# A change to a kernel

A Trainium2 kernel in Tile for eight cores. Each change is traced through the code before it is run; then its result is given, and at the end why.

## The reference

~~~python
import jax, jax.numpy as jnp
from jax import lax
import numpy as np
D_MODEL = 2048
BATCH = 1
SEQ = 256
DEPTH = 2
RET_HEADS = 8
RET_QK_DIM = D_MODEL // 16
RET_V_DIM = 2 * RET_QK_DIM
RET_QK_WIDTH = RET_HEADS * RET_QK_DIM
RET_V_WIDTH = RET_HEADS * RET_V_DIM
RET_CHUNK = 128
RET_ROT_BASE = 10000.0
SWA_HEAD_DIM = 64
SWA_Q_HEADS = D_MODEL // SWA_HEAD_DIM
SWA_KV_HEADS = 8
SWA_Q_WIDTH = SWA_Q_HEADS * SWA_HEAD_DIM
SWA_KV_WIDTH = SWA_KV_HEADS * SWA_HEAD_DIM
SWA_WINDOW = 128
SWA_BLOCK = 128
IN_SPLITS = (RET_QK_WIDTH, RET_QK_WIDTH, RET_V_WIDTH, RET_V_WIDTH,
             SWA_Q_WIDTH, SWA_KV_WIDTH, SWA_KV_WIDTH, SWA_Q_WIDTH,
             D_MODEL, D_MODEL)
IN_WIDTH = sum(IN_SPLITS)
EPS = 1e-6
kernel_name = "hybrid_retention_swa_sink_adaln"
def rms_norm(x, w):
    xf = x.astype(jnp.float32)
    y = xf * lax.rsqrt(jnp.mean(xf * xf, axis=-1, keepdims=True) + EPS)
    return (y * w.astype(jnp.float32)).astype(x.dtype)
def rotate(x, pos):
    half = x.shape[-1] // 2
    inv = 1.0 / (RET_ROT_BASE ** jnp.linspace(0.0, 1.0, half, dtype=jnp.float32))
    ang = pos[:, None] * inv[None, :]
    cos = jnp.cos(ang)[None, :, None, :]
    sin = jnp.sin(ang)[None, :, None, :]
    x1, x2 = x[..., :half], x[..., half:]
    return jnp.concatenate([x1 * cos - x2 * sin, x2 * cos + x1 * sin], axis=-1)
def retention(q, k, v):
    b, s, h, _ = q.shape
    nc = s // RET_CHUNK
    log_g = jnp.log1p(-jnp.exp2(-5.0 - jnp.arange(h, dtype=jnp.float32)))
    idx = jnp.arange(RET_CHUNK, dtype=jnp.float32)
    rel = idx[:, None] - idx[None, :]
    decay = jnp.where(rel >= 0, jnp.exp(log_g[:, None, None] * jnp.maximum(rel, 0.0)), 0.0)
    xi = jnp.exp(log_g[None, :] * (idx[:, None] + 1.0))[None, :, :, None]
    zeta = jnp.exp(log_g[None, :] * (RET_CHUNK - 1.0 - idx[:, None]))[None, :, :, None]
    g_chunk = jnp.exp(log_g * RET_CHUNK)[None, :, None, None]
    def to_chunks(t):
        return jnp.moveaxis(t.reshape(b, nc, RET_CHUNK, h, t.shape[-1]), 1, 0)
    def step(state, inp):
        qc, kc, vc = inp
        scores = jnp.einsum('bnhd,bmhd->bhnm', qc, kc) * decay
        inner = jnp.einsum('bhnm,bmhe->bnhe', scores, vc)
        cross = jnp.einsum('bnhd,bhde->bnhe', qc, state) * xi
        new_state = state * g_chunk + jnp.einsum('bmhd,bmhe->bhde', kc * zeta, vc)
        return new_state, inner + cross
    s0 = jnp.zeros((b, h, q.shape[-1], v.shape[-1]), jnp.float32)
    _, out = lax.scan(step, s0, (to_chunks(q), to_chunks(k), to_chunks(v)))
    return jnp.moveaxis(out, 0, 1).reshape(b, s, h, v.shape[-1])
def sliding_window_attention(q, k, v, sinks):
    b, s, hq, dh = q.shape
    hkv = k.shape[2]
    g = hq // hkv
    nb = s // SWA_BLOCK
    qb = q.reshape(b, nb, SWA_BLOCK, hkv, g, dh)
    def band(t):
        tb = t.reshape(b, nb, SWA_BLOCK, hkv, dh)
        prev = jnp.pad(tb, ((0, 0), (1, 0), (0, 0), (0, 0), (0, 0)))[:, :-1]
        return jnp.concatenate([prev, tb], axis=2)
    kb, vb = band(k), band(v)
    scores = jnp.einsum('bnqhgd,bnkhd->bnhgqk', qb, kb).astype(jnp.float32) * (dh ** -0.5)
    qi = jnp.arange(SWA_BLOCK)[:, None]
    ki = jnp.arange(2 * SWA_BLOCK)[None, :]
    dist = qi + SWA_BLOCK - ki
    in_window = (dist >= 0) & (dist < SWA_WINDOW)
    not_first = (jnp.arange(nb) > 0)[:, None, None]
    allowed = in_window[None] & (not_first | (ki >= SWA_BLOCK)[None])
    scores = jnp.where(allowed[None, :, None, None], scores, -jnp.inf)
    sink = sinks.astype(jnp.float32).reshape(hkv, g)[None, None, :, :, None, None]
    m = jnp.maximum(jnp.max(scores, axis=-1, keepdims=True), sink)
    p = jnp.exp(scores - m)
    probs = (p / (jnp.sum(p, axis=-1, keepdims=True) + jnp.exp(sink - m))).astype(v.dtype)
    out = jnp.einsum('bnhgqk,bnkhd->bnqhgd', probs, vb)
    return out.reshape(b, s, hq * dh)
def hybrid_layer(x, c_act, pos, norm_w, ada_w, ada_b, w_in, ret_gn_w, sinks, w_ret_o, w_swa_o, w_out):
    b, s, _ = x.shape
    shift, scale, gate = jnp.split(c_act @ ada_w + ada_b, 3, axis=-1)
    u = rms_norm(x, norm_w) * (1.0 + scale[:, None, :]) + shift[:, None, :]
    proj = u @ w_in
    offsets = []
    acc = 0
    for w in IN_SPLITS[:-1]:
        acc += w
        offsets.append(acc)
    rq, rk, rv, rg, sq, sk, sv, sg, mg_ret, mg_swa = jnp.split(proj, offsets, axis=-1)
    rq = rotate(rq.reshape(b, s, RET_HEADS, RET_QK_DIM).astype(jnp.float32), pos)
    rk = rotate(rk.reshape(b, s, RET_HEADS, RET_QK_DIM).astype(jnp.float32), pos) * (RET_QK_DIM ** -0.5)
    rv = rv.reshape(b, s, RET_HEADS, RET_V_DIM).astype(jnp.float32)
    r = retention(rq, rk, rv)
    mu = jnp.mean(r, axis=-1, keepdims=True)
    var = jnp.mean(jnp.square(r - mu), axis=-1, keepdims=True)
    r = ((r - mu) * lax.rsqrt(var + EPS)).reshape(b, s, RET_V_WIDTH)
    r = (r * ret_gn_w.astype(jnp.float32)).astype(x.dtype) * jax.nn.silu(rg)
    ret_y = r @ w_ret_o
    a = sliding_window_attention(sq.reshape(b, s, SWA_Q_HEADS, SWA_HEAD_DIM),
                                 sk.reshape(b, s, SWA_KV_HEADS, SWA_HEAD_DIM),
                                 sv.reshape(b, s, SWA_KV_HEADS, SWA_HEAD_DIM), sinks)
    swa_y = (a * jax.nn.silu(sg)) @ w_swa_o
    merged = jax.nn.sigmoid(mg_ret) * ret_y + jax.nn.sigmoid(mg_swa) * swa_y
    return x + gate[:, None, :] * (merged @ w_out)
def setup_float32(seed: int = 0) -> dict:
    key = jax.random.key(0)
    ks = jax.random.split(key, 14)
    d = D_MODEL
    f32 = jnp.float32
    nrm = lambda k, shape: jax.random.normal(k, shape, f32)
    return {
        "x": nrm(ks[0], (BATCH, SEQ, d)),
        "c": nrm(ks[1], (BATCH, d)),
        "norm_w": 1.0 + 0.02 * nrm(ks[2], (DEPTH, d)),
        "ada_w": nrm(ks[3], (DEPTH, d, 3 * d)) * (0.5 * d ** -0.5),
        "ada_b": 0.01 * nrm(ks[4], (DEPTH, 3 * d)),
        "w_in": nrm(ks[5], (DEPTH, d, IN_WIDTH)) * (d ** -0.5),
        "ret_gn_w": 1.0 + 0.02 * nrm(ks[6], (DEPTH, RET_V_WIDTH)),
        "attn_sinks": nrm(ks[7], (DEPTH, SWA_Q_HEADS)),
        "w_ret_o": nrm(ks[8], (DEPTH, RET_V_WIDTH, d)) * (RET_V_WIDTH ** -0.5),
        "w_swa_o": nrm(ks[9], (DEPTH, SWA_Q_WIDTH, d)) * (SWA_Q_WIDTH ** -0.5),
        "w_out": nrm(ks[10], (DEPTH, d, d)) * (d ** -0.5),
        "final_norm_w": 1.0 + 0.02 * nrm(ks[11], (d,)),
    }
def reference_float32(x, c, norm_w, ada_w, ada_b, w_in, ret_gn_w, attn_sinks, w_ret_o, w_swa_o, w_out, final_norm_w):
    c_act = jax.nn.silu(c)
    pos = jnp.arange(x.shape[1], dtype=jnp.float32)
    h = x
    for l in range(DEPTH):
        h = hybrid_layer(h, c_act, pos, norm_w[l], ada_w[l], ada_b[l], w_in[l], ret_gn_w[l],
                         attn_sinks[l], w_ret_o[l], w_swa_o[l], w_out[l])
    return rms_norm(h, final_norm_w)
_drawn_inputs = setup_float32
def setup_float32(seed=0):
    import zlib
    import numpy as np
    out = dict(_drawn_inputs(seed))
    spreads = {}
    factors = {'norm_w': 8.0, 'ada_b': 7.167, 'ret_gn_w': 8.0, 'attn_sinks': 8.0, 'final_norm_w': 2.909}
    for name, (base, spread) in spreads.items():
        noise = np.random.default_rng([zlib.crc32(name.encode()), seed]).standard_normal(out[name].shape)
        drawn = base * np.exp(spread * noise) if base else spread * noise
        out[name] = __import__('jax').numpy.asarray(drawn.astype(out[name].dtype))
    for name, factor in factors.items():
        out[name] = (out[name] * factor).astype(out[name].dtype)
    return out
def setup_inputs():
    return {k: jnp.asarray(v).astype(jnp.bfloat16) for k, v in setup_float32(0).items()}
def reference(**inputs):
    out = reference_float32(**{k: v.astype(jnp.float32) for k, v in inputs.items()})
    return jax.tree.map(lambda v: v.astype(jnp.bfloat16), out)
~~~

## The kernel

This version passes the check below. Parts that the changes do not touch are left out, as marked.

~~~python
import numpy as np
import concourse.bass as bass
from concourse import mybir
from concourse.replica_groups import get_cc_xor_peer_info
BF = mybir.dt.bfloat16
HF = mybir.dt.float16
F32 = mybir.dt.float32
ALU = mybir.AluOpType
ACT = mybir.ActivationFunctionType
AX = mybir.AxisListType
D = 2048
EPS = 1e-6
WINDOW = 4
def input_shard_spec():
    return {}
def _tables():
    half = 64
    inv = 1.0 / (10000.0 ** np.linspace(0.0, 1.0, half, dtype=np.float32).astype(np.float64))
    pos = np.arange(256, dtype=np.float64)
    ang = inv[:, None] * pos[None, :]
    cos = np.concatenate([np.cos(ang), np.cos(ang)], 0).astype(np.float32)
    sin = np.concatenate([np.sin(ang), -np.sin(ang)], 0).astype(np.float32)
    rot = np.concatenate([cos[:64], sin[:64]], 1)
    h = np.arange(8, dtype=np.float64)
    log_g = np.log1p(-np.exp2(-5.0 - h))
    par = np.stack([1 - h % 2, h % 2, log_g], 1).astype(np.float32)
    return rot, par
def kernel(tc, ins, outs):
    nc = tc.nc
    PS = bass.MemoryType.PSUM
# ... lines 31 to 38 left out
    with (
        tc.tile_pool(name="wt", bufs=1) as wp,
        tc.tile_pool(name="cst", bufs=1) as cp,
        tc.tile_pool(name="xch", bufs=1) as xp_,
        tc.tile_pool(name="wk", bufs=2) as kp,
        tc.tile_pool(name="vp", bufs=1) as vp,
        tc.tile_pool(name="psP", bufs=3, space=PS) as psP,
        tc.tile_pool(name="psA", bufs=4, space=PS) as psA,
        tc.tile_pool(name="psM", bufs=1, space=PS) as psM,
    ):
        hist = []
        hold = {}
        def load(dst, src):
            i = nc.sync.dma_start(out=dst, in_=src)
            if len(hist) >= WINDOW:
                tc.add_manual_dep(
                    i.ins, hist[-WINDOW].ins.name,
                    mybir.DependencyInfo(mybir.DependencyClass.Sync, mybir.DependencyReason.DATA),
                    reason="load window")
            hist.append(i)
        def load_cols(dst, mat, col0, width, kper=None, order=None):
            v = mat.rearrange("(k p) n -> p k n", p=128)
            if kper is None:
                kper = max(1, min(16, 1024 // width))
            for k0 in order or range(0, 16, kper):
                load(dst[:, k0:k0 + kper, :], v[:, k0:k0 + kper, bass.ds(sp * width + col0, width)])
        rows = cp.tile([64, 128], BF, name="rows")
        nc.vector.memset(rows[:], 0.0)
        vrow = cp.tile([32, 256], BF, name="vrow")
        nc.vector.memset(vrow[:], 0.0)
        xn = wp.tile([128, 2, 2048], BF, name="xn", tag="w_swa_o")
        xv = x.rearrange("(h p) d -> p h d", p=128)
        ident = cp.tile([128, 128], BF, name="ident")
        nc.gpsimd.memset(ident[:], 1.0)
        nc.gpsimd.affine_select(ident[:], ident[:], pattern=[[-1, 128]], compare_op=ALU.is_equal, fill=0.0, base=0, channel_multiplier=1)
        ident_h = cp.tile([128, 128], HF, name="ident_h")
# ... lines 75 to 79 left out
        warm = cp.tile([128, 1], F32, name="warm")
# ... lines 81 to 86 left out
        xo = cp.tile([128, 2, 256], BF, name="xo")
        NW, GN, AB = 6, 8, 0
        KORD = [k // 2 + 8 * (k % 2) for k in range(16)]
        sink_b = cp.tile([128, 2, 4], BF, name="sink_b")
        def vec_rows(r0, vec2d):
            nc.sync.dma_start(out=vrow[r0:r0 + vec2d.shape[0], :], in_=vec2d[:, bass.ds(sp * 256, 256)])
        ada = ins["ada_w"]
        ada_t = {}
        def load_ada(l, part):
            t = wp.tile([128, 16, 256], BF, name="ada", tag="ada%d" % (part % 2))
            load_cols(t, ada[l], part * D, 256)
            ada_t[l, part] = t
        WA, WG, WM, WO, WS, WX = {}, {}, {}, {}, {}, {}
        def load_A(l):
            w = ins["w_in"][l]
            t = wp.tile([128, 16, 896], BF, name="wA")
            load_cols(t[:, :, 256:512], w, 6144, 256, order=(0, 8, 4, 12) if l == 0 else None)
            v = w.rearrange("(k p) n -> p k n", p=128)
            for k0 in range(0, 16, 4):
# ... lines 106 to 114 left out
        def load_G(l):
            w = ins["w_in"][l]
            t = wp.tile([128, 16, 512], BF, name="wG")
            load_cols(t[:, :, 0:256], w, 4096, 256)
            load_cols(t[:, :, 256:512], w, 9216, 256)
            WG[l] = t
        def load_M(l):
            w = ins["w_in"][l]
            t = wp.tile([128, 16, 512], BF, name="wM")
            load_cols(t[:, :, 0:256], w, 11264, 256)
            load_cols(t[:, :, 256:512], w, 13312, 256)
            WM[l] = t
        def load_O(l):
            for dct, nm in ((WO, "w_ret_o"), (WS, "w_swa_o")):
                t = wp.tile([128, 16, 256], BF, name=nm)
                load_cols(t, ins[nm][l], 0, 256)
                dct[l] = t
        def load_X(l):
            t = wp.tile([128, 16, 256], BF, name="wX")
            load_cols(t, ins["w_out"][l], 0, 256)
            WX[l] = t
        SH, SC, GT = 0, 1, 2
# ... lines 137 to 141 left out
        pe_po = cp.tile([128, 3], F32, name="pe_po")
        nc.sync.dma_start(out=pe_po[:], in_=par_d[bass.ds(sp, 1), :].broadcast_to([128, 3]))
        rot = cp.tile([128, 512], F32, name="rot")
# ... lines 145 to 147 left out
        dec = cp.tile([128, 2, 128], F32, name="dec")
        mask = cp.tile([128, 256], BF, name="mask")
        load_G(0)
        frow = cp.tile([128, 256], BF, name="frow")
        t0 = wp.tile([128, 8, 256], F32, name="t0", tag="wM")
        u0 = vp.tile([128, 16, 258], HF, name="u0", tag="v")
        junk = wp.tile([128, 4, 1024], BF, name="junk", tag="wX")
# ... lines 155 to 168 left out
        ident_f = cp.tile([128, 128], F32, name="ident_f")
        nc.gpsimd.memset(ident_f[:], 1.0)
        nc.gpsimd.affine_select(ident_f[:], ident_f[:], pattern=[[-1, 128]], compare_op=ALU.is_equal, fill=0.0, base=0, channel_multiplier=1)
        ones_f = cp.tile([128, 128], F32, name="ones_f")
        nc.vector.memset(ones_f[:], 1.0)
        half_f = cp.tile([128, 1], F32, name="half_f")
        nc.vector.memset(half_f[:], 0.5)
        nhalf = cp.tile([128, 1], F32, name="nhalf")
        nc.vector.memset(nhalf[:], -0.5)
        ones_b = cp.tile([128, 1], HF, name="ones_b")
        nc.vector.memset(ones_b[:], 1.0)
        lns = cp.tile([128, 1], F32, name="lns")
        nc.vector.memset(lns[:], float(np.log(128 ** -0.5 / 64)))
        kz = []
        for l in range(2):
            t = cp.tile([128, 2, 256], HF, name="kz%d" % l)
# ... lines 185 to 187 left out
        crow = cp.tile([64, 128], F32, name="crow")
        nc.scalar.activation(crow[0:16, :], rows[0:16, :], ACT.Tanh, scale=0.5)
        nc.vector.scalar_tensor_tensor(crow[0:16, :], crow[0:16, :], 1.0, rows[0:16, :], ALU.add, ALU.mult)
        chl = cp.tile([64, 128], BF, name="chl")
# ... lines 192 to 195 left out
        cact = cp.tile([128, 16, 2], BF, name="cact")
        PW = 260
        rX = {(l, h): xp_.tile([128, 8, PW], HF, name="rX%d%d" % (l, h)) for l, h in ((1, 0), (1, 1), (2, 0))}
        rX[2, 1] = rX[1, 1]
        rR = [xp_.tile([128, 8, 2, 128], HF, name="rR%d" % h) for h in range(2)]
        rA = [xp_.tile([128, 8, 2, 128], HF, name="rA%d" % h) for h in range(2)]
        rM = [xp_.tile([128, 8, 2, 128], HF, name="rM%d" % h) for h in range(2)]
        rS = [xp_.tile([128, 8, 2], F32, name="rS%d" % i) for i in range(2)]
        sX = {(l, h): xp_.tile([128, PW], HF, name="sX%d%d" % (l, h)) for l in (1, 2) for h in range(2)}
        sR = [xp_.tile([128, 2, 128], HF, name="sR%d" % h) for h in range(2)]
        sA = [xp_.tile([128, 2, 128], HF, name="sA%d" % h) for h in range(2)]
        sM = [xp_.tile([128, 2, 128], HF, name="sM%d" % h) for h in range(2)]
        sS = [xp_.tile([128, 2], F32, name="sS%d" % i) for i in range(2)]
        rP = [xp_.tile([128, 256], HF, name="rP%d" % l) for l in range(2)]
        rQ = {(l, h): xp_.tile([128, 8, l], F32, name="rQ%d%d" % (l, h)) for l in (1, 2) for h in range(2)}
        sQ = {(l, h): xp_.tile([128, l], F32, name="sQ%d%d" % (l, h)) for l in (1, 2) for h in range(2)}
# ... lines 212 to 214 left out
        with tc.collective(replica_groups=groups, shared_outs=shared, sems=2 + 1 + 4 + 12 + 2 + 4 + 1 + 1) as cc:
            sem_i = [0]
            def gather(dst, src, pat):
                send(dst, src, pat)()
            def send(dst, src, pat):
                s = cc.sems[sem_i[0]]
                sem_i[0] += 1
                inc = cc.remote_dma_broadcast_einops(dst, src, remote_sem=s, repeat=pat)
                return lambda: cc.wait_inc(s, inc, acquire=[dst])
            P3 = "R p c -> S p R c"
            P4 = "R p a c -> S p R a c"
            vecs = cp.tile([128, 32, 2], F32, name="vecs")
            def matvec(l, part):
                ps = psM.tile([128, 2, 2], F32, name="ps_mod", tag="m")
                t = ada_t[l, part]
                for j in range(2):
                    for k in range(16):
                        nc.tensor.matmul(ps[:, j, :], lhsT=t[:, k, j * 128:(j + 1) * 128], rhs=cact[:, k, :],
                                         start=k == 0, stop=k == 15)
                r = kp.tile([128, 2], F32, name="modr")
                nc.vector.tensor_reduce(r[:], ps[:], AX.X, ALU.add)
                return r
            def bias(l, part):
                return vecs[:, AB + l * 3 + part, :]
            scw = {}
            fin = {}
            gth = {}
            def mod_scale(l, mid=None):
                r = matvec(l, SC)
                if mid:
                    mid()
                t = cp.tile([128, 2], F32, name="scw%d" % l)
                nc.vector.scalar_tensor_tensor(t[:], r[:], 1.0, bias(l, SC), ALU.add, ALU.add)
                if l == 0:
                    nc.vector.tensor_tensor(sS[0][:], t[:], vecs[:, NW + l, :], ALU.mult)
                    fin["s"] = send(rS[0][:], sS[0][:], P3)
                else:
                    nc.vector.tensor_tensor(t[:], t[:], vecs[:, NW + l, :], ALU.mult)
                scw[l] = t
            def mod_shift(l):
                r = matvec(l, SH)
                if l == 0:
                    nc.vector.tensor_tensor(sS[1][:], r[:], bias(l, SH), ALU.add)
                    gather(rS[1][:], sS[1][:], P3)
                else:
                    for j in range(2):
                        nc.vector.tensor_tensor(sX[1, 1][:, 129 * j + 128:129 * j + 129], r[:, j:j + 1],
                                                bias(l, SH)[:, j:j + 1], ALU.add)
            def mod_gate(l):
                r = matvec(l, GT)
                t = cp.tile([128, 2], F32, name="gth%d" % l)
                nc.vector.tensor_tensor(t[:], r[:], bias(l, GT), ALU.add)
                nc.vector.tensor_scalar(t[:], t[:], 0.5, None, ALU.mult)
                gth[l] = t
            clock = [0.0]
            bgs = []
            def run(gen):
                for dt in gen:
                    clock[0] += dt
                    for b in list(bgs):
                        while b[1] <= clock[0]:
                            try:
                                b[1] = max(b[1], clock[0]) + next(b[0])
                            except StopIteration:
                                bgs.remove(b)
                                break
            def back(gen, delay=0.0):
                bgs.append([gen, clock[0] + delay])
            def finish():
                for _ in bgs[0][0]:
                    pass
                bgs.pop(0)
            def finish_until(n):
                while len(bgs) > n:
                    finish()
            xT = [cp.tile([128, 2, 256], F32, name="xT%d" % l) for l in range(2)]
            def pay_x(l, h, j):
                hs = slice(h * 128, (h + 1) * 128)
                w = 129 if h == 1 else 128
                last = nc.vector.tensor_scalar(sX[l, h][:, j * w:j * w + 128], xT[l][:, j, hs], scw[l][:, j:j + 1], None, ALU.mult)
                if h == 0:
                    if j == 0:
                        tc.add_manual_dep(
                            hist[hold[1]].ins, last.ins.name,
                            mybir.DependencyInfo(mybir.DependencyClass.Sync, mybir.DependencyReason.DATA),
                            reason="exchange first")
                    gather(rX[l, h][:, :, j * w:j * w + w], sX[l, h][:, j * w:j * w + w], P3)
            def send_x(l, h):
                hs = slice(h * 128, (h + 1) * 128)
                pay = sX[l, h]
                sq = kp.tile([128, 2, 128], HF, name="sq")
                nc.scalar.activation(sq[:], xT[l][:, :, hs], ACT.Square)
                yield
                if h == 1:
                    gather(rX[l, h][:].bitcast(F32), pay[:].bitcast(F32), P3)
                ps = psM.tile([128, 1], F32, name="ps_ss", tag="m")
                for j in range(2):
                    nc.tensor.matmul(ps[:], lhsT=sq[:, j, :], rhs=ones_b[:], start=j == 0, stop=j == 1)
                nc.vector.tensor_copy(sQ[l, h][:], ps[:])
                gather(rQ[l, h][:], sQ[l, h][:], P3)
            def row(col, dst):
                dg = kp.tile([128, 2, 128], F32, name="dg")
                for j in range(2):
                    nc.vector.tensor_scalar(dg[:, j, :], ident_f[:], col[:, j:j + 1], None, ALU.mult)
                ps = psP.tile([128, 256], F32, name="ps_row", tag="p")
                nc.tensor.matmul(ps[:], lhsT=ones_f[:], rhs=dg[:].rearrange("p a b -> p (a b)"), start=True, stop=True)
                nc.scalar.copy(dst, ps[:])
            def rows_x():
                ps = psP.tile([128, 2, 256], F32, name="ps_xn", tag="p")
                for h in range(2):
                    for j in range(2):
                        nc.tensor.transpose(ps[:, h, j * 128:(j + 1) * 128], xT[1][:, j, h * 128:(h + 1) * 128], ident_f[:])
                nc.scalar.copy(xT[0][:], ps[:])
            def rows_mm(pw, h, t, ks):
                for k in ks:
                    nc.tensor.matmul(pw[:], lhsT=rM[h][:, k // 2, k % 2, :], rhs=WX[1][:, k, t * 128:(t + 1) * 128],
                                     start=k == 0, stop=k == 15)
            def rows_out(pw, h, t):
                ts = slice(t * 128, (t + 1) * 128)
                a = kp.tile([128, 2, 128], F32, name="mga", tag="f512")
                nc.vector.tensor_tensor(a[:, 0, :], pw[:], fin["g"][:, ts], ALU.mult)
                nc.vector.tensor_tensor(a[:, 0, :], a[:, 0, :], xT[0][:, h, ts], ALU.add)
                nc.scalar.activation(a[:, 1, :], a[:, 0, :], ACT.Square, accum_out=sQ[2, h][:, t:t + 1])
                nc.vector.tensor_tensor(sX[2, h][:, ts], a[:, 0, :], frow[:, ts], ALU.mult)
            def stats(l, h):
                r = rQ[l, h][:]
                ms = kp.tile([128, 1], F32, name="ms")
                nc.vector.tensor_reduce(ms[:], r.rearrange("p a b -> p (a b)"), AX.X, ALU.add)
                nc.vector.tensor_scalar(ms[:], ms[:], 1.0 / D, EPS, ALU.mult, ALU.add)
                rn = kp.tile([128, 1], F32, name="rn")
                nc.gpsimd.tensor_tensor(rn[:], ms[:], nhalf[:], ALU.pow)
                return rn
            rbc = cp.tile([128, 256], F32, name="rbc")
            def drain(gen):
                for _ in gen:
                    pass
            def recv_x(h):
                rn = stats(1, h)
                dg = kp.tile([128, 2, 128], F32, name="dg")
                nc.vector.tensor_scalar(dg[:, 0, :], ident_f[:], rn[:], None, ALU.mult)
                ps = psM.tile([128, 128], F32, name="ps_bc", tag="m")
                nc.tensor.matmul(ps[:], lhsT=ones_f[:], rhs=dg[:, 0, :], start=True, stop=True)
                nc.scalar.copy(rbc[:, h * 128:(h + 1) * 128], ps[:])
            GR = dict(sq=(WA, 256, 2, 0), rqk=(WA, 0, 2, 2), skv=(WA, 512, 1, 4), rv=(WA, 640, 2, 5),
                      rg=(WG, 0, 2, 7), sg=(WG, 256, 2, 9), mr=(WM, 0, 2, 11), ms=(WM, 256, 2, 13))
            bt = cp.tile([128, 16], F32, name="bt")
            hbt = cp.tile([128, 16], F32, name="hbt")
            L = [{}, {}]
            done = set()
            def ltile(l, name, shape, dt=HF):
                if name not in L[l]:
                    L[l][name] = vp.tile(shape, dt, name="%s%d" % (name, l), tag=name)
                return L[l][name]
            pend = {}
            def swap(l):
# ... lines 370 to 381 left out
                t = vp.tile([128, 2, 256], HF, name="blend", tag="rot_b")
# ... lines 383 to 386 left out
            def proj(l, g, h=None, chunk=4):
                W, c0, nt, ti = GR[g]
                w = W[l]
                if l == 0:
                    wd = 256 if g == "sq" else 257
                    held = []
                    for t in range(nt):
                        ps = psP.tile([128, 257], F32, name="p_" + g, tag="p")
                        for i, k in enumerate(KORD):
                            nc.tensor.matmul(ps[:, 0:wd], lhsT=w[:, k, c0 + t * 128:c0 + (t + 1) * 128], rhs=u0[:, k, 0:wd],
                                             start=i == 0, stop=i == 15)
                            if i % chunk == chunk - 1:
                                yield chunk * wd * 0.000516
                        if g == "sq":
                            held.append(ps)
                            continue
                        nc.vector.tensor_copy(bt[:, ti + t:ti + t + 1], ps[:, 256:257])
                        evac0(g, t, ps[:, 0:256])
                    if g == "sq":
                        yield held
                    return
                else:
                    wd = 129 if h == 1 else 128
                    r = rX[1, h]
                    rhs = lambda k: r[:, k // 2, (k % 2) * wd:(k % 2) * wd + wd]
                ps = psP.tile([128, nt, wd], F32, name="p_" + g, tag="p")
                for t in range(nt):
                    for i, k in enumerate(list(range(0, 16, 2)) + list(range(1, 16, 2))):
                        nc.tensor.matmul(ps[:, t, :], lhsT=w[:, k, c0 + t * 128:c0 + (t + 1) * 128], rhs=rhs(k),
                                         start=i == 0, stop=i == 15)
                        if i % chunk == chunk - 1:
                            yield chunk * wd * 0.000516
                if h == 0 and (g, 1) not in pend:
                    pend[g, 0] = ps
                else:
                    if h == 1:
                        pend[g, 1] = True
                        nc.vector.tensor_copy(bt[:, ti:ti + nt], ps[:, :, 128])
                        if g in ("mr", "ms"):
                            nc.vector.tensor_scalar(hbt[:, ti:ti + nt], ps[:, :, 128], 0.5, None, ALU.mult)
                        if (g, 0) in pend:
                            evac(l, g, 0, pend.pop((g, 0)))
                    evac(l, g, h, ps)
            def sq_bias(held):
                ps = psM.tile([128, 2], F32, name="ps_sqb", tag="m")
                for t in range(2):
                    for k in range(16):
                        nc.tensor.matmul(ps[:, t:t + 1], lhsT=WA[0][:, k, 256 + t * 128:384 + t * 128], rhs=u0[:, k, 256:257],
                                         start=k == 0, stop=k == 15)
                nc.vector.tensor_copy(bt[:, 0:2], ps[:])
                for t in range(2):
                    evac0("sq", t, held[t][:, 0:256])
            def evac0(g, t, z):
                ti = GR[g][3] + t
                b = bt[:, ti:ti + 1]
                if g == "sq":
                    hi = vp.tile([128, 256], HF, name="qhi%d" % t)
# ... lines 444 to 449 left out
                elif g == "rqk":
                    cos, sin = rot[:, 0:256], rot[:, 256:512]
                    ra = vp.tile([128, 256], F32, name="rot_a%d" % t, tag="rot_a")
                    rb = vp.tile([128, 256], F32, name="rot_b%d" % t, tag="rot_b")
# ... lines 454 to 459 left out
                elif g == "skv":
                    k = kz[0]
                    b8 = kp.tile([128, 1], F32, name="b8")
                    nc.vector.tensor_scalar(b8[:], b, 0.125, None, ALU.mult)
                    zk = kp.tile([128, 256], F32, name="zk", tag="f512")
# ... lines 465 to 469 left out
                    nc.vector.tensor_copy(k[64:128, 1, :], k[0:64, 1, :])
                elif g == "rv":
                    nc.scalar.activation(ltile(0, "rvb", [128, 2, 256])[:, t, :], z[:], ACT.Identity, bias=b)
                else:
                    hb = hbt[:, ti:ti + 1]
                    nc.vector.tensor_scalar(hb, b, 0.5, None, ALU.mult)
                    if g in ("rg", "sg"):
                        th = kp.tile([128, 256], HF, name="th", tag="th")
                        nc.scalar.activation(th[:], z[:], ACT.Tanh, scale=0.5, bias=hb)
                        nc.vector.tensor_scalar(th[:], th[:], 1.0, None, ALU.add)
                        nc.vector.scalar_tensor_tensor(ltile(0, "gate", [128, 4, 256])[:, (0 if g == "rg" else 2) + t, :],
                                                       z[:], b, th[:], ALU.add, ALU.mult)
                    else:
                        nc.scalar.activation(ltile(0, "tm", [128, 4, 256])[:, (0 if g == "mr" else 2) + t, :], z[:], ACT.Tanh,
                                             scale=0.5, bias=hb)
                if t == GR[g][2] - 1:
                    done.add((0, g, None))
            def evac(l, g, h, ps):
                W, c0, nt, ti = GR[g]
                n, cs = 128, slice(h * 128, (h + 1) * 128)
                zt = kp.tile([128, 2, 128], F32, name="z", tag="z")
                nc.vector.tensor_tensor(zt[:, 0:nt, :], ps[:, :, 0:n], rbc[:, cs].unsqueeze(1).broadcast_to([128, nt, 128]), ALU.mult)
                z = zt[:, 0:nt, :]
                def biased(out):
                    for t in range(nt):
                        nc.scalar.activation(out[:, t, :], z[:, t, :], ACT.Identity, bias=bt[:, ti + t:ti + t + 1])
                bc2 = lambda t: t.unsqueeze(1).broadcast_to([t.shape[0], 2, n])
                if g == "sq":
                    biased(ltile(1, "qs", [128, 2, 256])[:, :, cs])
                elif g == "rqk":
                    zb = kp.tile([128, 2, 128], F32, name="zb", tag="zb")
                    biased(zb)
                    cos, sin = rot[:, 0:256][:, cs], rot[:, 256:512][:, cs]
                    a = vp.tile([128, 2, n], F32, name="rot_a")
                    b = vp.tile([128, 2, n], F32, name="rot_b")
# ... lines 505 to 508 left out
                    if h != 0:
                        swap(l)
                elif g == "skv":
                    kv = ltile(l, "kv", [128, 256])
                    biased(kv[:, cs].unsqueeze(1))
                    nc.vector.tensor_scalar(kz[1][0:64, 0, cs], kv[0:64, cs], 0.125, None, ALU.mult)
                    nc.vector.tensor_scalar(kz[1][64:128, 1, cs], kv[0:64, cs], 0.125, None, ALU.mult)
                elif g == "rv":
                    biased(ltile(l, "rvb", [128, 2, 256])[:, :, cs])
                elif g in ("rg", "sg"):
                    j = 0 if g == "rg" else 2
                    th = kp.tile([128, 2, n], HF, name="th", tag="th")
                    zb = kp.tile([128, 2, 128], F32, name="zb", tag="zb")
                    biased(zb)
                    nc.scalar.activation(th[:], zb[:], ACT.Tanh, scale=0.5)
                    nc.vector.scalar_tensor_tensor(ltile(l, "gate", [128, 4, 256])[:, j:j + 2, cs], th[:], 1.0, zb[:], ALU.add, ALU.mult)
                else:
                    tm = ltile(l, "tm", [128, 4, 256])
                    j = 0 if g == "mr" else 2
                    for t in range(2):
                        nc.scalar.activation(tm[:, j + t, cs], z[:, t, :], ACT.Tanh, scale=0.5, bias=hbt[:, ti + t:ti + t + 1])
                done.add((l, g, h))
            def att(l, h):
                hs = slice(h * 128, (h + 1) * 128)
                qk, qs = L[l]["qk"], L[l]["qs"]
                n = h + 1
                gated = lambda g: (l, g, None if l == 0 else h) in done
                nk = 128 * n
                k0 = 256 - nk
                ps = psA.tile([128, 2, 128], F32, name="ps_s", tag="a")
                for i in range(n):
                    nc.tensor.matmul(ps[:, 2 - n + i, :], lhsT=qk[:, 1, i * 128:(i + 1) * 128], rhs=qk[:, 0, hs], start=True, stop=True)
                pv = psA.tile([128, 3, 128], HF, name="pv", tag="a")
# ... lines 542 to 544 left out
                st = kp.tile([128, 2, 128], HF, name="st")
# ... lines 546 to 549 left out
                mx = kp.tile([128, 4], F32, name="mx")
                pss = []
                for p in range(2):
                    pw = psA.tile([128, 2, 256], F32, name="ps_w", tag="a")
                    nc.tensor.matmul(pw[:, :, 0:nk], lhsT=ident[:], rhs=mask[:, k0:].unsqueeze(1).broadcast_to([128, 2, nk]),
                                     start=True, stop=False)
                    if l == 0:
                        for e in range(2):
                            for i in range(2):
                                nc.tensor.matmul(pw[:, e, 0:nk], lhsT=qs[:, 2 * p + e, hs], rhs=kz[l][:, i, 0:nk],
                                                 start=False, stop=i == 1 and e == 1)
                    else:
                        nc.tensor.matmul(pw[:, :, 0:nk], lhsT=qs[:, p, hs], rhs=kz[l][:, :, 0:nk], start=False, stop=True)
                    nc.vector.tensor_reduce(mx[:, 2 * p:2 * p + 2], pw[:, :, 0:nk], AX.X, ALU.max)
                    pss.append(pw)
                    yield 0.3
                nm = kp.tile([128, 4], F32, name="nm")
                nc.vector.tensor_tensor(mx[:], mx[:], sink_b[:, l, :], ALU.max)
                nc.vector.tensor_scalar(nm[:], mx[:], -1.0, None, ALU.mult)
                es = kp.tile([128, 4], F32, name="es")
                nc.vector.tensor_tensor(es[:], sink_b[:, l, :], nm[:], ALU.add)
                den = kp.tile([128, 4], F32, name="den")
                pb = kp.tile([128, 4, 256], HF, name="pb")
# ... lines 573 to 576 left out
                pr = psA.tile([128, 256], F32, name="pr", tag="a")
                for i in range(n):
                    nc.tensor.matmul(pr[:], lhsT=st[:, 2 - n + i, :], rhs=L[l]["vv%d" % i][:, 64:320], start=i == 0, stop=i == n - 1)
                bn = kp.tile([128, 6], F32, name="bn")
                nc.vector.bn_stats(bn[:], pr[:])
                mv = kp.tile([128, 2], F32, name="mv")
                nc.vector.bn_aggr(mv[:], bn[:])
                gn = kp.tile([128, 1], F32, name="gn")
                nc.vector.tensor_scalar(gn[:], mv[:, 1:2], 4.0, EPS / 1024, ALU.mult, ALU.add)
                nc.gpsimd.tensor_tensor(gn[:], gn[:], nhalf[:], ALU.pow)
                ro = kp.tile([128, 256], HF, name="ro", tag="b256")
# ... lines 588 to 592 left out
                pt = psA.tile([128, 4, 2, 128], HF, name="pt_p", tag="a")
# ... lines 594 to 597 left out
                pT = kp.tile([128, 4, 2, 128], HF, name="pT")
                nc.vector.tensor_copy(pT[:, 0:2, 0:n, :], pt[:, 0:2, 0:n, :])
                nc.scalar.copy(pT[:, 2:4, 0:n, :], pt[:, 2:4, 0:n, :])
                pt = psA.tile([128, 2, 128], HF, name="pt_r", tag="a")
# ... lines 602 to 604 left out
                po = psA.tile([128, 4, 64], F32, name="po", tag="a")
# ... lines 606 to 608 left out
                ao = kp.tile([128, 4, 64], HF, name="ao", tag="b256")
# ... lines 610 to 617 left out
                pa = psA.tile([128, 2, 128], HF, name="pt_a", tag="a")
# ... lines 619 to 624 left out
            def oproj(l, h):
                hs = slice(h * 128, (h + 1) * 128)
                tm = L[l]["tm"]
                for t in range(2):
                    po = psP.tile([128, 2, 128], F32, name="po2", tag="p")
                    for i, (w, r) in enumerate(((WO[l], rR[h]), (WS[l], rA[h]))):
                        for k in range(16):
                            nc.tensor.matmul(po[:, i, :], lhsT=w[:, k, t * 128:(t + 1) * 128], rhs=r[:, k // 2, k % 2, :],
                                             start=k == 0, stop=k == 15)
                            if k % 4 == 3:
                                yield 0.264
                    a = kp.tile([128, 2, 128], F32, name="mga", tag="f512")
                    nc.vector.scalar_tensor_tensor(a[:], tm[:, t::2, hs], 1.0, po[:], ALU.add, ALU.mult)
                    nc.vector.tensor_tensor(sM[h][:, t, :], a[:, 0, :], a[:, 1, :], ALU.add)
                    if (l, h) == (1, 1):
                        gather(rM[h][:, :, t, :], sM[h][:, t, :], P3)
                if (l, h) != (1, 1):
                    gather(rM[h][:], sM[h][:], P4)
            def wout(l, h):
                hs = slice(h * 128, (h + 1) * 128)
                for t in range(2):
                    pw = psP.tile([128, 128], F32, name="pw", tag="p")
                    for k in range(16):
                        nc.tensor.matmul(pw[:], lhsT=WX[l][:, k, t * 128:(t + 1) * 128], rhs=rM[h][:, k // 2, k % 2, :],
                                         start=k == 0, stop=k == 15)
                        if k % 4 == 3:
                            yield 0.264
                    nc.vector.scalar_tensor_tensor(xT[l + 1][:, t, hs], pw[:], gth[l][:, t:t + 1], xT[l][:, t, hs], ALU.mult, ALU.add)
                    pay_x(l + 1, h, t)
            def prologue():
                ms = cp.tile([128, 2], F32, name="ms0")
                ms4 = cp.tile([128, 2, 2], F32, name="ms4")
                for q in range(2):
                    xq = xn[:, :, q * 1024:(q + 1) * 1024]
                    nc.scalar.activation(junk[:, q, :], xq[:, 0, :], ACT.Square, accum_out=ms4[:, 0, q:q + 1])
                    nc.vector.scalar_tensor_tensor(junk[:, 2 + q, :], xq[:, 1, :], 1.0, xq[:, 1, :], ALU.mult, ALU.mult,
                                                   accum_out=ms4[:, 1, q:q + 1])
                nc.vector.tensor_tensor(ms[:], ms4[:, :, 0], ms4[:, :, 1], ALU.add)
                nc.vector.tensor_scalar(ms[:], ms[:], 1.0 / D, EPS, ALU.mult, ALU.add)
                rn0 = cp.tile([128, 2], F32, name="rn0")
                nc.gpsimd.tensor_tensor(rn0[:], ms[:], nhalf[:].broadcast_to([128, 2]), ALU.pow)
                pxs = [psA.tile([128, 4, 2, 128], BF, name="px", tag="a") for g in range(4)]
                for h, q in ((1, 0), (0, 0), (1, 1), (0, 1)):
                    for k in range(8 * q, 8 * q + 8):
                        nc.tensor.transpose(pxs[k // 4][:, k % 4, h, :], xn[:, h, k * 128:(k + 1) * 128], ident[:])
                ps_c = psM.tile([128, 64], BF, name="ps_c", tag="m")
                nc.tensor.transpose(ps_c[:], chl[:], ident[0:64, 0:64])
                nc.vector.tensor_copy(cact[:].rearrange("p k t -> p t k"), ps_c[:].rearrange("p (t k) -> p t k", t=2)[:, :, 0:16])
                def vectors():
                    ps_v = psP.tile([128, 2, 32], BF, name="ps_v", tag="p")
                    for j in range(2):
                        nc.tensor.transpose(ps_v[:, j, :], vrow[:, j * 128:(j + 1) * 128], ident[0:32, 0:32])
                    nc.vector.tensor_copy(vecs[:].rearrange("p a j -> p j a"), ps_v[:])
                dg = kp.tile([128, 2, 128], F32, name="dg")
                for h in range(2):
                    nc.vector.tensor_scalar(dg[:, h, :], ident[:], rn0[:, h:h + 1], None, ALU.mult)
                mod_scale(0, vectors)
                ps = psP.tile([128, 2, 128], F32, name="ps_bc0", tag="p")
                nc.tensor.matmul(ps[:], lhsT=ones_f[:], rhs=dg[:], start=True, stop=True)
                nc.scalar.copy(junk[:, 0, :], pxs[3][:].rearrange("p k h n -> p (k h n)"))
                nc.scalar.copy(rbc[:], ps[:].rearrange("p a b -> p (a b)"))
                ps_w = psP.tile([128, 512], F32, name="ps_warm", tag="p")
                for i in range(2):
                    nc.tensor.matmul(ps_w[:], lhsT=ident[:], rhs=xn[:, 0, 0:512], start=True, stop=True)
                for e, g, src in ((nc.vector, 2, pxs[2][:].rearrange("p k h n -> p k (h n)")),
                                  (nc.gpsimd, 3, junk[:, 0, :].rearrange("p (k n) -> p k n", k=4))):
                    e.tensor_tensor(t0[:, 4 * g - 8:4 * g - 4, :], src,
                                    rbc[:].unsqueeze(1).broadcast_to([128, 4, 256]), ALU.mult)
                def modulate(k):
                    r = rS[0][:, k // 2, k % 2:k % 2 + 1]
                    if k < 8:
                        px = pxs[k // 4][:, k % 4, :, :].rearrange("p h n -> p (h n)")
                        nc.vector.scalar_tensor_tensor(u0[:, k, 0:256], px, r, rbc[:], ALU.mult, ALU.mult)
                    else:
                        nc.scalar.activation(u0[:, k, 0:256], t0[:, k - 8, :], ACT.Copy, scale=r)
                fin["s"]()
                for k in KORD[:8]:
                    modulate(k)
                mod_shift(0)
                for k in KORD[8:]:
                    modulate(k)
                nc.vector.tensor_copy(u0[:, :, 256], rS[1][:].rearrange("p a b -> p (a b)"))
                nc.scalar.copy(rot[64:128, 0:256], rot[0:64, 0:256])
                nc.scalar.activation(rot[64:128, 256:512], rot[0:64, 256:512], ACT.Copy, scale=-1.0)
                for held in proj(0, "sq"):
                    pass
                sq_bias(held)
                pv = nc.gpsimd.partition_id()
                nc.gpsimd.tensor_copy(xo[:], xn[:, :, bass.ds(pv * 256, 256)])
                nc.gpsimd.memset(mask[:], 0.0)
                nc.gpsimd.affine_select(mask[:], mask[:], pattern=[[-1, 256]], compare_op=ALU.is_ge, fill=-1e30,
                                        base=128, channel_multiplier=1)
                nc.gpsimd.affine_select(mask[:], mask[:], pattern=[[1, 256]], compare_op=ALU.is_ge, fill=-1e30,
                                        base=-1, channel_multiplier=-1)
                ex = kp.tile([128, 2, 128], F32, name="ex", tag="f512")
                nc.gpsimd.iota(ex[:], pattern=[[-128, 2], [1, 128]], base=128, channel_multiplier=-1,
                               allow_small_or_imprecise_dtypes=True)
                nc.gpsimd.affine_select(ex[:, 1, :], ex[:, 1, :], pattern=[[1, 128]], compare_op=ALU.is_ge, fill=0.0,
                                        base=0, channel_multiplier=-1)
                nc.scalar.activation(dec[:], ex[:], ACT.Exp, scale=pe_po[:, 2:3], bias=lns[:])
                nc.gpsimd.affine_select(dec[:, 1, :], dec[:, 1, :], pattern=[[1, 128]], compare_op=ALU.is_ge, fill=0.0,
                                        base=0, channel_multiplier=-1)
            def program():
                late_loads()
                for g in ("rqk", "skv", "rv"):
                    run(proj(0, g))
                back(att(0, 0), 1.5)
                back(att(0, 1), 5.5)
                run(proj(0, "rg"))
                run(proj(0, "sg"))
                px = psP.tile([128, 2, 2, 128], BF, name="pxo", tag="p")
                for j in range(2):
                    for h in range(2):
                        nc.tensor.transpose(px[:, j, h, :], xo[:, h, j * 128:(j + 1) * 128], ident[:])
                nc.vector.tensor_copy(xT[0][:].rearrange("p j (h n) -> p j h n", h=2), px[:])
                mod_gate(0)
                run(proj(0, "mr"))
                run(proj(0, "ms"))
                finish_until(0)
                run(oproj(0, 0))
                run(oproj(0, 1))
                mod_scale(1)
                run(wout(0, 0))
                g = send_x(1, 0)
                next(g)
                mod_shift(1)
                drain(g)
                run(wout(0, 1))
                g1 = send_x(1, 1)
                next(g1)
                def qv1(g, h):
                    gen = proj(1, g, h)
                    if g == "sq":
                        for i in range(6):
                            clock[0] += next(gen)
                            if i == 1 and h == 0:
                                drain(g1)
                                rows_x()
                        recv_x(h)
                    run(gen)
                for g, h in (("sq", 0), ("rqk", 0), ("sq", 1), ("rqk", 1), ("skv", 0), ("skv", 1), ("rv", 0), ("rv", 1)):
                    qv1(g, h)
                back(att(1, 0), 2)
                back(att(1, 1), 6)
                for g in ("rg", "sg"):
                    for h in range(2):
                        run(proj(1, g, h))
                run(proj(1, "mr", 1))
                mod_gate(1)
                run(proj(1, "ms", 1))
                gr = cp.tile([128, 256], F32, name="grow")
                row(gth[1], gr[:])
                fin["g"] = gr
                run(proj(1, "mr", 0))
                run(proj(1, "ms", 0))
                finish_until(0)
                run(oproj(1, 0))
                run(oproj(1, 1))
            def ending():
                ot = [wp.tile([128, 8, 256], BF, name="ot", tag=("wG", "wM")[h]) for h in range(2)]
                def scale(eng, h, rn, q, p0=0, p1=128):
                    qs = slice(2 * q, 2 * q + 2)
                    if eng:
                        nc.scalar.activation(ot[h][p0:p1, qs], rX[2, h][p0:p1, qs, 0:256], ACT.Copy, scale=rn[p0:p1])
                    else:
                        nc.vector.tensor_scalar(ot[h][p0:p1, qs], rX[2, h][p0:p1, qs, 0:256], rn[p0:p1], None, ALU.mult)
                def store(eng, h, c0, c1, p0=0, p1=128):
                    eng.dma_start(out=out[h * 128 + p0:h * 128 + p1, c0:c1],
                                  in_=ot[h][p0:p1].rearrange("p a b -> p (a b)")[:, c0:c1])
                pw = [psP.tile([128, 128], F32, name="pwr", tag="p") for t in range(2)]
                for t in range(2):
                    rows_mm(pw[t], 0, t, range(16))
                    rows_out(pw[t], 0, t)
                got_q = send(rQ[2, 0][:], sQ[2, 0][:], P3)
                got_x = send(rX[2, 0][:, :, 0:256], sX[2, 0][:, 0:256], P3)
                pw = [psA.tile([128, 128], F32, name="pwr", tag="a") for t in range(2)]
                for t in range(2):
                    for b in range(2):
                        rows_mm(pw[t], 1, t, range(b, 16, 2))
                rows_out(pw[0], 1, 0)
                got_x1 = [send(rX[2, 1][:, :, 0:128], sX[2, 1][:, 0:128], P3)]
                got_q()
                rn = stats(2, 0)
                rows_out(pw[1], 1, 1)
                got_q = send(rQ[2, 1][:], sQ[2, 1][:], P3)
                got_x1.append(send(rX[2, 1][:, :, 128:256], sX[2, 1][:, 128:256], P3))
                got_x()
                for q in range(4):
                    scale(q % 2, 0, rn, q)
                    store(nc.sync, 0, q * 512, q * 512 + 512)
                got_q()
                rn = stats(2, 1)
                for g in got_x1:
                    g()
                for q in (0, 3, 1, 2):
                    scale(q == 3, 1, rn, q)
                for q in (0, 1, 3, 2):
                    store(nc.sync, 1, q * 512, q * 512 + 512)
            with tc.manual_schedule(engines={mybir.EngineType.PE, mybir.EngineType.Pool, mybir.EngineType.DVE, mybir.EngineType.Activation}):
# ... lines 824 to 829 left out
~~~

## The check

Each version is built for the chip and then run in the instruction-level simulator with its race detector on. The run must end, and the outputs must be finite and agree with the reference within bounds. A version can fail by a data race, a semaphore race, a deadlock, NaN or inf, wrong values, a read of memory that it has not written, or a refusal by the build. The simulator fills memory that was never written with NaN and refuses most reads of bytes that still belong to an earlier tile. Tile gives a tile its slot at its first write; tiles of one tag take their slots in the order in which the code first writes them, while other ready work may be reordered; a deadlock over slots is found when the kernel is built.

## Change 1, to the kernel above

~~~diff
--- before.py
+++ after.py
@@ -293,7 +293,7 @@
                 w = 129 if h == 1 else 128
                 last = nc.vector.tensor_scalar(sX[l, h][:, j * w:j * w + 128], xT[l][:, j, hs], scw[l][:, j:j + 1], None, ALU.mult)
                 if h == 0:
-                    if j == 0:
+                    if j == 1:
                         tc.add_manual_dep(
                             hist[hold[1]].ins, last.ins.name,
                             mybir.DependencyInfo(mybir.DependencyClass.Sync, mybir.DependencyReason.DATA),
@@ -684,7 +684,7 @@
                 nc.scalar.copy(junk[:, 0, :], pxs[3][:].rearrange("p k h n -> p (k h n)"))
                 nc.scalar.copy(rbc[:], ps[:].rearrange("p a b -> p (a b)"))
                 ps_w = psP.tile([128, 512], F32, name="ps_warm", tag="p")
-                for i in range(2):
+                for i in range(4):
                     nc.tensor.matmul(ps_w[:], lhsT=ident[:], rhs=xn[:, 0, 0:512], start=True, stop=True)
                 for e, g, src in ((nc.vector, 2, pxs[2][:].rearrange("p k h n -> p k (h n)")),
                                   (nc.gpsimd, 3, junk[:, 0, :].rearrange("p (k n) -> p k n", k=4))):
@@ -754,12 +754,14 @@
                 next(g1)
                 def qv1(g, h):
                     gen = proj(1, g, h)
-                    if g == "sq":
-                        for i in range(6):
+                    if (g, h) == ("sq", 0):
+                        for i in range(3):
                             clock[0] += next(gen)
-                            if i == 1 and h == 0:
-                                drain(g1)
-                                rows_x()
+                        drain(g1)
+                        rows_x()
+                    elif (g, h) in (("rqk", 0), ("sq", 1)):
+                        for i in range(3 if h == 0 else 6):
+                            clock[0] += next(gen)
                         recv_x(h)
                     run(gen)
                 for g, h in (("sq", 0), ("rqk", 0), ("sq", 1), ("rqk", 1), ("skv", 0), ("skv", 1), ("rv", 0), ("rv", 1)):
~~~

### Trace

1. The hunks in order.
 - Hunk 1, `pay_x`: the manual dependency "exchange first" is now recorded at `j == 1`. It touches the load `hist[hold[1]]` and one DVE op that writes `sX[1, 0]`.
 - Hunk 2, `prologue`: the warm-up matmuls into `ps_w` (psP tag "p") go from 2 to 4.
 - Hunk 3, `qv1`: for ("sq", 0), `drain(g1)` and `rows_x()` come after 3 chunks. `recv_x(0)` moves into ("rqk", 0) after 3 chunks. ("sq", 1) keeps 6 chunks and then `recv_x(1)`. This touches psM tag "m", psP tag "p", `rbc`, `rQ`, kp tags "dg", "ms" and "rn", and `xT[0]`.

2. Hunk 1, direction. `load` passes `i.ins` first and the older load's name second, so the first argument waits for the second. Here `hist[hold[1]].ins` waits for `last`, the `tensor_scalar` into `sX[1, 0]`. `wout` calls `pay_x(l + 1, h, t)` with t = 0 then 1, and it runs only for l = 0. Therefore h == 0 and j == 1 occurs exactly once, as j == 0 did. The load now waits for the write of columns 128:256 instead of 0:128.

3. Can that wait close a cycle? Suppose something needed by the j = 1 op sits behind the held load. Between the two ops come the gather of `rX[1, 0][:, :, 0:128]`, the t = 1 matmuls, and the DVE ops on `xT[1][:, 1, 0:128]`. The matmuls read `WX[0]`, `rM[0]`, `gth[0]` and `xT[0]`, all of which the t = 0 trip already needed. The t = 1 columns belong to the same `load_cols` calls, each of which brings all 256 columns, so no new load is required. Loads reached only through the WINDOW chain behind the held one were not needed at j = 0 and are not needed at j = 1.

4. The gather of j = 0 is one more candidate: its transfer could stand behind the held load. In `program`, only PE is in `manual_schedule`. The SP queue is ordered by the scheduler by readiness, and the held load is not ready until j = 1 is placed, while the j = 0 gather reads only columns 0:128. The transfer therefore likely does not queue behind it. `late_loads` is left out, so the exact load is unknown, but consumers of layer 1 weights come after `wout(0, 0)` or were already served. The dependency only delays a load; it removes no data edge. No cycle shows.

5. Hunk 2. `ps_w` is [128, 512] fp32, 2048 bytes, one bank. All four matmuls use `start=True, stop=True` on the same bytes from the same engine. The Trainium skill states in its PSUM page that matmuls start and complete in program order, so the writes do not conflict. Nothing reads `ps_w`, and its tile is released after the fourth write. The operands are `ident` bf16 and `xn[:, 0, 0:512]` bf16, with N = 512 at the limit. `xn` shares the tag "w_swa_o", but `xo` is copied from it later in `prologue`, so the slot is held past this point anyway.

6. Hunk 3, yields. With nt = 2 and chunk = 4, `proj(1, g, h)` yields after i = 3, 7, 11, 15 for each t, making 8 yields. Taking 3 or 6 leaves the generator alive and `run(gen)` finishes it. After 3 yields the chain for t = 0 is open with 12 of 16 matmuls. `bgs` is empty then because of `finish_until(0)`, so advancing `clock[0]` by hand skips nothing.

7. Does an interposed matmul clear that open chain's bits? The open group is in the `p_sq` or `p_rqk` bank. `rows_x` writes `ps_xn`, its own psP slot; `drain(g1)` writes `ps_ss` and `recv_x` writes `ps_bc`, both in psM. PSUM tiles are padded to a bank, so the start flags clear other banks only. The chain's accumulation survives.

8. The moved producer: is `rbc[:, 0:128]` read before `recv_x(0)` rewrites it? In layer 1 only `evac` reads `rbc`. For ("sq", 0), `h == 0 and (g, 1) not in pend` holds, so the result goes to `pend["sq", 0]` with no evac. ("rqk", 0) likewise ends in `pend`. The first evac is at the end of ("sq", 1): `evac(l, "sq", 0, pend.pop(...))`, then h = 1. By then `recv_x(0)` has run within rqk 0 and `recv_x(1)` after 6 chunks of sq 1. Both halves of `rbc` are current. The old `rbc` from the prologue was last read by `modulate`, long before, and Tile tracks that write-after-read.

9. Data of `recv_x(0)`: `stats(1, 0)` reads `rQ[1, 0]`, gathered by `drain(g)` before `wout(0, 1)`. For `recv_x(1)`, `rQ[1, 1]` is gathered in `drain(g1)`, now one chunk later, still ahead of sq 1. `rhs` for ("sq", 1) reads `rX[1, 1]`, also gathered there. `next(g1)` wrote the `sq` tile before; `mod_shift(1)` filled `sX[1, 1]` column 128 of each 129 earlier. The order of `send` calls is unchanged, so every semaphore index is the same on each core, and no wait moves away from its transfer.

10. Slots. psP has three: sq 0 (held in pend), `ps_xn` (freed by the ACT copy into `xT[0]`), rqk 0 (held). sq 1 takes the slot of `ps_xn`. At its end evac frees sq 0 and sq 1; rqk 1 then fits and frees rqk 0. The first-write order sq 0, ps_xn, rqk 0, sq 1 is the old order. psM has one slot, taken as `ps_ss`, `ps_bc`, `ps_bc`; each is evacuated (DVE copy to `sQ`, ACT copy to `rbc`) before the next needs it, without PE work later in program order.

11. In-order engines. In `recv_x(0)` PE waits for `dg` on DVE, which waits for Pool `pow`, which waits for `ms` on DVE, which needs `rQ[1, 0]` only. None depends on later rqk matmuls. `rows_x` reads all of `xT[1]`, written by both `wout` calls, and overwrites `xT[0]`, whose last reader is `wout(0, 1)`.

12. Weighing. The riskiest new access is the late write of `rbc[:, 0:128]`; it is closed by `if h == 0 and (g, 1) not in pend:`, which defers every h = 0 evacuation past `recv_x(0)`. The remaining doubt is the unseen value of `hold[1]`. The forecast is a pass.

Verdict before the run: it passes the check (chance of passing: 93 in 100).

### Result

The version passed the check.

## Why change 1 passed

A near version gave wrong values:

~~~text
AssertionError: relative error 1.003341e-01 > 2e-2
assert 0.10033413999324743 < 0.02
~~~

From that version to this one:

~~~diff
--- before.py
+++ after.py
@@ -760,6 +760,6 @@
                         drain(g1)
                         rows_x()
-                    elif g == "rqk":
-                        for i in range(3):
+                    elif (g, h) in (("rqk", 0), ("sq", 1)):
+                        for i in range(3 if h == 0 else 6):
                             clock[0] += next(gen)
                         recv_x(h)
~~~

The place most likely to break is the moved refresh of `rbc`, the per-token 1/rms factor. Until `recv_x(h)` rewrites half h, it still holds the layer-0 values that `prologue` put there.

In layer 1 only `evac` reads it. `if h == 0 and (g, 1) not in pend:` parks `("sq", 0)` and `("rqk", 0)`, so the first reads come at the end of `("sq", 1)`: `evac` for half 0, then for half 1. In this version `recv_x(0)` has run inside `("rqk", 0)`, and `recv_x(1)` has run after 6 of the 8 chunks of `("sq", 1)`. Both halves are fresh, and Tile orders each read after the write that precedes it in the code.

The near version's `elif g == "rqk":` left `("sq", 1)` without a refresh and called `recv_x(1)` only inside `("rqk", 1)`. `evac(1, "sq", 1, ps)` then multiplied by the layer-0 `rbc[:, 128:256]`, so the attention queries of tokens 128 to 255 got the wrong scale. The bytes were written and ordered, so neither a race nor a NaN arises, only the relative error 1.003341e-01; the message does not name the lines, but these are the only ones that differ. The rule follows from how Tile tracks accesses: a dependency follows program order and cannot tell that a value is stale.

The other edits are harmless: the added matmuls write the unread `ps_w`, and the held load waits for a later op.

On a chip. No chip run of this version is shown, and a pass in the simulator leaves that open.

The trace in hindsight. The forecast was right. Step 8 decided it: it asked whether `rbc` is read before it is rewritten and found both `recv_x` calls ahead of the first `evac`. The near version breaks exactly that order for half 1.

Step 12 names the write of `rbc[:, 0:128]` as the riskiest, though the half that failed in the near version is `rbc[:, 128:256]`, which step 8 also closed.

Steps 3 and 12 are wrong in a detail that changes nothing. Step 3 says that the matmuls read `gth[0]` and `xT[0]`; they read only `WX[0]` and `rM[0]`, and the DVE `scalar_tensor_tensor` after them reads the other two. Step 12 says that the `pend` test defers every h = 0 evacuation; it does not defer `("mr", 0)` and `("ms", 0)`, which run after their h = 1 halves and so long after `recv_x(0)`.

Step 4 leans on a guess, "ordered by the scheduler by readiness", about the SP queue, whose order the printed code does not fix; nor does it show on which queue the gather is issued. Steps 3 and 4 also rest on the left-out `late_loads` and `hold[1]`. The pass settles that the moved dependency makes no cycle in this build.

To carry over. When a change moves the refresh of a reused buffer among pipelined stages, find the first reader of each half, including deferred evacuations, and check that the refresh precedes it in program order. A stale value whose bytes are written and ordered raises no race or NaN.
